# A change to a kernel

A Trainium2 kernel in Tile. Each change is traced through the code before it is run; then its result is given, and at the end why.

## The inputs

From the reference program:

~~~python
D_MODEL = 1024
BATCH = 1
SEQ = 512
DEPTH = 1
DEC_BATCH = 8
DEC_SEQ = 1
PAST_LEN = 1024
PAGE_SIZE = 128
ATT_GROUPS = ((128, 1), (512, 4), (2048, 16))
N_GROUPS = 3
ATT_HEADS = 8
ATT_HEAD_DIM = 64
ATT_WIDTH = N_GROUPS * ATT_HEADS * ATT_HEAD_DIM
ATT_OUT = ATT_HEADS * ATT_HEAD_DIM
HG_HEADS = 8
HG_DK = 128
HG_DV = D_MODEL // HG_HEADS
HG_CHUNK = 64
PEER_HEADS = 8
PEER_KEYS = 128
PEER_EXPERTS = PEER_KEYS * PEER_KEYS
PEER_TOPK = 16
PEER_QDIM = 256
PEER_HALF = PEER_QDIM // 2
PEER_BLOCK = 256
EPS = 1e-6
IN_SPLITS = (ATT_WIDTH, ATT_WIDTH, ATT_WIDTH, HG_HEADS * HG_DK, HG_HEADS * HG_DK, HG_HEADS * HG_DV, HG_HEADS * HG_DV, D_MODEL, D_MODEL)
IN_WIDTH = sum(IN_SPLITS)
IN_OFFSETS = tuple(int(o) for o in np.cumsum(IN_SPLITS)[:-1])
kernel_name = 'hybrid_dilswa_hgrn2_peer_step'
_drawn_inputs = setup_inputs
def setup_inputs(seed: int = 0) -> dict:
    key = jax.random.key(seed)
    ks = iter(jax.random.split(key, 32))
    def nrm(shape, scale=1.0):
        return jax.random.normal(next(ks), shape, jnp.float32) * scale
    def gain(shape):
        return 1.0 + 0.02 * jax.random.normal(next(ks), shape, jnp.float32)
    kv_tail = (2, ATT_HEADS, ATT_HEAD_DIM)
    return {
        'x_prompt': nrm((BATCH, SEQ, D_MODEL)),
        'x_sample': nrm((DEC_BATCH, DEC_SEQ, D_MODEL)),
        'cache_kv_w128': nrm((DEPTH, DEC_BATCH, min(ATT_GROUPS[0][0], PAST_LEN)) + kv_tail),
        'cache_kv_w512': nrm((DEPTH, DEC_BATCH, min(ATT_GROUPS[1][0], PAST_LEN)) + kv_tail),
        'cache_kv_w2048': nrm((DEPTH, DEC_BATCH, min(ATT_GROUPS[2][0], PAST_LEN)) + kv_tail),
        'state_hgrn': nrm((DEPTH, DEC_BATCH, HG_HEADS, HG_DK, HG_DV), 0.5),
        'c_prompt': nrm((BATCH, D_MODEL)),
        'c_sample': nrm((DEC_BATCH, D_MODEL)),
        'w_ada': nrm((DEPTH, D_MODEL, 6 * D_MODEL), 0.5 * D_MODEL ** -0.5),
        'b_ada': nrm((DEPTH, 6 * D_MODEL), 0.02),
        'norm1_w': gain((DEPTH, D_MODEL)),
        'norm2_w': gain((DEPTH, D_MODEL)),
        'w_in': nrm((DEPTH, D_MODEL, IN_WIDTH), D_MODEL ** -0.5),
        'q_norm_w': gain((DEPTH, ATT_HEAD_DIM)),
        'k_norm_w': gain((DEPTH, ATT_HEAD_DIM)),
        'hg_lb_logits': nrm((DEPTH + 1, HG_HEADS * HG_DK)),
        'hg_norm_w': gain((DEPTH, HG_DV)),
        'w_br_a': nrm((DEPTH, ATT_OUT, D_MODEL), ATT_OUT ** -0.5),
        'w_br_b': nrm((DEPTH, HG_HEADS * HG_DV, D_MODEL), (HG_HEADS * HG_DV) ** -0.5),
        'w_o': nrm((DEPTH, D_MODEL, D_MODEL), D_MODEL ** -0.5),
        'w_peer_q': nrm((DEPTH, D_MODEL, PEER_HEADS * PEER_QDIM), D_MODEL ** -0.5),
        'peer_subkeys': nrm((DEPTH, 2, PEER_KEYS, PEER_HALF), PEER_HALF ** -0.5),
        'peer_u': nrm((DEPTH, PEER_EXPERTS, D_MODEL), D_MODEL ** -0.5),
        'peer_v': nrm((DEPTH, PEER_EXPERTS, D_MODEL), PEER_HEADS ** -0.5),
    }
def setup_inputs(seed=0):
    import zlib
    import numpy as np
    out = dict(_drawn_inputs(seed))
    spreads = {}
    factors = {'cache_kv_w128': 5.661,
     'cache_kv_w512': 5.106,
     'cache_kv_w2048': 7.142,
     'norm1_w': 2.874,
     'norm2_w': 18.774,
     'q_norm_w': 8.0,
     'k_norm_w': 4.185,
     'hg_norm_w': 8.0}
    for name, (base, spread) in spreads.items():
        noise = np.random.default_rng([zlib.crc32(name.encode()), seed]).standard_normal(out[name].shape)
        drawn = base * np.exp(spread * noise) if base else spread * noise
        out[name] = __import__('jax').numpy.asarray(drawn.astype(out[name].dtype))
    for name, factor in factors.items():
        out[name] = (out[name] * factor).astype(out[name].dtype)
    return out
~~~

## The kernel

This version passes the check below. Parts that the changes do not touch are left out, as marked.

~~~python
from contextlib import ExitStack
from functools import partial
import numpy as np
import concourse.bass as bass
import concourse.tile as tile
from concourse import mybir
from concourse.masks import make_identity
from concourse._compat import with_exitstack
F32 = mybir.dt.float32
F32R = mybir.dt.float32r
BF16 = mybir.dt.bfloat16
I32 = mybir.dt.int32
U32 = mybir.dt.uint32
U8 = mybir.dt.uint8
AF = mybir.ActivationFunctionType
ALU = mybir.AluOpType
AX = mybir.AxisListType
PSUM = bass.MemoryType.PSUM
DRAM = bass.MemoryType.DRAM
P = 128
D = 1024
KC = D // P
NT = 512
NS = 8
N = NT + NS
NH = N // 2
EPS = 1e-6
NEG = -1.0e30
LEVELS = (64, 32, 16, 8, 4, 2, 1)
NGE = 20
NB = 3 * P
NCAND = 4 * 16 + 12 * 4
GI = 4
RAW = 4
LAG = 4
GT = ((), (0,), (1,), (2,), (3,), (4,), (5,), (6,7))
AT = (0, 0, 1, 1, 1, 1, 1, 1)
AH = (0, 1, 2)
def shape_constants():
    j = np.arange(P)
    t = np.arange(NT)
    m0 = np.full((P, 4, NT), NEG, np.float32)
    for r in range(4):
        d = (r + 4 * j)[:, None] - t[None, :]
        m0[:, r][(d >= 0) & (d <= 128)] = 0.0
    d = j[:, None] - j[None, :]
    m12 = np.full((P, 2, P), NEG, np.float32)
    m12[:, 0][d >= 0] = 0.0
    m12[:, 1][(d >= 0) & (d % 4 == 0)] = 0.0
    lv = np.zeros((P, len(LEVELS) + 2, 64), np.float32)
    s = j[:, None]
    for i, L in enumerate(LEVELS):
        q = j[j // L % 2 == 1][None, :]
        lv[:, i] = (s // (2 * L) == q // (2 * L)) & (s // L % 2 == 0)
    lv[:, -2:] = (s == j[None, :]).reshape(P, 2, 64)
    reset = np.ones((P, NT), np.float32)
    reset[:, ::P] = 0.0
    iota = np.broadcast_to(np.arange(P, dtype=np.float32), (P, P)).copy()
    bd = np.zeros((P, P), np.float32)
    bd[:64, :64] = bd[64:, 64:] = 1.0 / 64
    return {"m0": m0.reshape(P, -1), "m12": m12.reshape(P, -1), "lv": lv.reshape(P, -1),
            "reset": reset, "iota": iota, "bd": bd}
@with_exitstack
def layer(ctx, tc, A, O, K):
    nc = tc.nc
    act, dve, pool, pe, dma, dma2 = nc.scalar, nc.vector, nc.gpsimd, nc.tensor, nc.sync, nc.sync
    cp = ctx.enter_context(tc.tile_pool(name="cp", bufs=1))
    dr = ctx.enter_context(tc.tile_pool(name="dr", bufs=1, space=DRAM))
    ident = cp.tile([P, P], F32, name="ident")
    make_identity(nc, ident)
    eps = cp.tile([P, 1], F32, name="eps")
    pool.memset(eps, EPS)
    ones_d = cp.tile([P, P], F32, name="ones_d")
    pool.memset(ones_d, 1.0 / D)
    iota = cp.tile([P, P], F32, name="iota")
    cols = cp.tile([P, 84], F32, name="cols")
    modsT = cp.tile([P, 48, 10], F32, name="modsT")
    c20 = cp.tile([P, KC, 20], F32R, name="c20")
    a1 = cp.tile([P, KC, 9], F32, name="a1")
    a2 = cp.tile([P, KC, 9], F32, name="a2")
    lb = cp.tile([P, 8], F32, name="lb")
    oml = cp.tile([P, 8], F32, name="oml")
    wq8 = cp.tile([P, 1], F32, name="wq8")
    d_x = dr.tile([P, KC, N], F32, name="d_x")
    d_s = dr.tile([KC, 2, P, N], F32, name="d_s")
    d_q = dr.tile([NS, 3, 512], F32, name="d_q")
    d_kv = dr.tile([NS, 3, 2, 512], F32, name="d_kv")
    d_hv = dr.tile([8, NS, P], F32, name="d_hv")
    d_h2 = dr.tile([NS, D], F32, name="d_h2")
    d_si = dr.tile([NS, 8, 16], I32, name="d_si")
    d_sg = dr.tile([NS, 8, 16], F32, name="d_sg")
    d_G = dr.tile([NB // 32, P, P * 32], F32, name="d_G")
    def col(i):
        return cols[:, i:i + 1]
    C_B, C_N1, C_N2, C_L0, C_L1, C_Q, C_K, C_HG = 0, 48, 56, 64, 72, 80, 81, 82
    def split(hi, lo, src, eng=None):
        act.activation(hi, src, AF.Copy)
        return (eng or dve).tensor_tensor(out=lo, in0=src, in1=hi.bitcast(F32), op=ALU.subtract)
    pP = ctx.enter_context(tc.tile_pool(name="pP", bufs=2, space=PSUM))
    pA = ctx.enter_context(tc.tile_pool(name="pA", bufs=4, space=PSUM))
    wp = ctx.enter_context(tc.tile_pool(name="wp", bufs=3, side="right"))
    yb = ctx.enter_context(tc.tile_pool(name="yb", bufs=1, side="right"))
    mix = ExitStack()
    xp = mix.enter_context(tc.tile_pool(name="xp", bufs=1, side="right"))
    hs_ = ExitStack()
    fp = hs_.enter_context(tc.tile_pool(name="fp", bufs=1))
    def bank(name="pa"):
        return pA.tile([P, 512], F32, tag="pa", name=name)
    def pair_bank():
        return pP.tile([P, 2, 512], F32, tag="pp", name="pp")
    def half(ps):
        return ps[:, :, :NH]
    def two(t):
        return t.rearrange("p (s n) -> p s n", s=2)
    def yblk(name):
        return yb.tile([P, N], F32, tag="yb", name=name, bufs=6)
    def wtile(tag, dt, bufs=3):
        return wp.tile([P, KC * P], dt, tag=tag, name=tag, bufs=bufs)
    def wload(src, kc, width, eng=None):
        raw = wtile("raw", F32, RAW)
        r = raw[:, :kc * width].rearrange("p (k c) -> p k c", k=kc)
        dma.dma_start(r, src.rearrange("(k p) c -> p k c", p=P))
        hi, lo = wtile("whi", F32R), wtile("wlo", F32R)
        n = kc * width
        split(hi[:, :n], lo[:, :n], raw[:, :n], eng)
        return [x[:, :n].rearrange("p (k c) -> p k c", k=kc) for x in (hi, lo)]
    def proj(src, kc, xhi, xlo, eng=None):
        whi, wlo = wload(src, kc, P, eng)
        ps = pair_bank()
        for k in range(kc):
            first, last = k == 0, k == kc - 1
            for w, x, n in ((whi, xhi, 0), (whi, xlo, 1), (wlo, xhi, 2)):
                for s in range(2):
                    pe.matmul(ps[:, s, :NH], w[:, k, :], x[:, k, s * NH:(s + 1) * NH],
                              start=first and n == 0, stop=last and n == 2)
        return ps
    def mods(lo_s, hi_s):
        for s in range(lo_s, hi_s):
            pb = pair_bank()
            ps, pt = pb[:, 0], pb[:, 1]
            for k2 in range(2):
                whi, wlo = wload(A["w_ada"][0, k2 * 512:(k2 + 1) * 512, s * 256:(s + 1) * 256], 4, 256)
                for k in range(4):
                    kk = k2 * 4 + k
                    pe.matmul(ps[0:20, :256], c20[:, kk, :], whi[:, k, :], start=kk == 0, stop=False)
                    pe.matmul(ps[0:10, :256], c20[:, kk, 0:10], wlo[:, k, :], start=False, stop=kk == 7)
            mrow = yblk("mrow")[:20, :256]
            act.activation(mrow, ps[0:20, :256], AF.Copy)
            for i in range(2):
                pe.transpose(out=pt[:, i * 20:i * 20 + 20], in_=mrow[:, i * P:(i + 1) * P], identity=ident[:20, :20])
            p3 = pt[:, :40].rearrange("p (i n) -> p i n", i=2)
            m3 = modsT[:, 2 * s:2 * s + 2]
            dve.tensor_tensor(out=m3, in0=p3[:, :, 0:10], in1=cols[:, 2 * s:2 * s + 2, None].to_broadcast([P, 2, 10]), op=ALU.add)
            dve.tensor_tensor(out=m3, in0=p3[:, :, 10:20], in1=m3, op=ALU.add)
    def gain(a, sc0, w0):
        dve.scalar_tensor_tensor(out=a, in0=modsT[:, sc0:sc0 + 8, 0:9], scalar=1.0,
                                 in1=cols[:, w0:w0 + 8, None].to_broadcast([P, 8, 9]),
                                 op0=ALU.add, op1=ALU.mult)
    def rms_bc(src):
        ps = pair_bank()
        for c in range(KC):
            sq = yblk("sq")
            act.activation(sq, src[:, c], AF.Square)
            for s in range(2):
                pe.matmul(ps[:, s, :NH], ones_d, sq[:, s * NH:(s + 1) * NH], start=c == 0, stop=c == KC - 1)
        rs = yblk("rs")
        act.activation(two(rs), half(ps), AF.Sqrt, bias=eps)
        dve.reciprocal(rs, rs)
        return rs
    def modulate(src, rs, a, sh0, hi, lo, hs, each=None):
        dve.tensor_tensor(out=hs, in0=src[:, :, NT:], in1=rs[:, None, NT:].to_broadcast([P, KC, NS]), op=ALU.mult)
        dve.tensor_mul(hs, hs, a[:, :, 1:9])
        dve.tensor_add(hs, hs, modsT[:, sh0:sh0 + 8, 1:9])
        split(hi[:, :, NT:], lo[:, :, NT:], hs)
        for c in range(KC):
            t = yblk("t")
            dve.tensor_mul(t[:, :NT], src[:, c, :NT], rs[:, :NT])
            dve.tensor_scalar(t[:, :NT], t[:, :NT], a[:, c, 0:1], modsT[:, sh0 + c, 0:1], op0=ALU.mult, op1=ALU.add)
            split(hi[:, c, :NT], lo[:, c, :NT], t[:, :NT], pool if c % 2 else dve)
            if each:
                each(c, t)
    hT_hi = fp.tile([P, KC, N], F32R, name="hT_hi")
    hT_lo = fp.tile([P, KC, N], F32R, name="hT_lo")
    with tc.tile_pool(name="st", bufs=1) as st:
        xT = st.tile([P, KC, N], F32, name="xT")
        rows = st.tile([84, P], F32, name="rows")
# ... lines 187 to 195 left out
        c10 = st.tile([10, D], F32, name="c10")
# ... lines 197 to 199 left out
        x_tm = st.tile([P, 4, D], F32, name="x_tm")
        xs = st.tile([NS, D], F32, name="xs")
# ... lines 202 to 205 left out
        pc = bank()
        pe.transpose(out=pc[:, :84], in_=rows, identity=ident[:84, :84])
        dve.tensor_copy(cols, pc[:, :84])
        dve.tensor_scalar(wq8, col(C_Q), 0.125, None, op0=ALU.mult)
        sg = st.tile([10, D], F32, name="sg")
# ... lines 211 to 213 left out
        for c in range(KC):
            pe.transpose(out=pc[:, c * 10:c * 10 + 10], in_=sg[:, c * P:(c + 1) * P], identity=ident[:10, :10])
        cT = st.tile([P, KC, 10], F32, name="cT")
        dve.tensor_copy(cT, pc[:, :80].rearrange("p (c n) -> p c n", n=10))
        act.activation(c20[:, :, 0:10], cT, AF.Copy)
        dve.tensor_tensor(out=c20[:, :, 10:20], in0=cT, in1=c20[:, :, 0:10].bitcast(F32), op=ALU.subtract)
        mx = st.tile([P, 8], F32, name="mx")
        e0 = st.tile([P, 8], F32, name="e0")
        e1 = st.tile([P, 8], F32, name="e1")
# ... lines 223 to 232 left out
        gain(a1, 8, C_N1)
        for c in range(KC):
            pt = bank("px")
            for i in range(4):
                pe.transpose(out=pt[:, i * P:(i + 1) * P], in_=x_tm[:, i, c * P:(c + 1) * P], identity=ident)
            act.activation(xT[:, c, :NT], pt, AF.Copy)
        pt = bank("px")
        for c in range(KC):
            pe.transpose(out=pt[:, c * 8:c * 8 + 8], in_=xs[:, c * P:(c + 1) * P], identity=ident[:NS, :NS])
        dve.tensor_copy(xT[:, :, NT:], pt[:, :64].rearrange("p (c n) -> p c n", n=8))
        dma2.dma_start(d_x, xT)
        rs = rms_bc(xT)
        hs = st.tile([P, KC, NS], F32, name="hs")
        modulate(xT, rs, a1, 0, hT_hi, hT_lo, hs)
    att = xp.tile([P, 4, N], F32, name="att")
    hg = xp.tile([P, KC, N], F32, name="hg")
    ph_ = ExitStack()
    hb = ph_.enter_context(tc.tile_pool(name="hb", bufs=1))
    def hblk(name):
        return hb.tile([P, N], F32, tag="hb", name=name, bufs=12)
    def wcol(c0):
        return A["w_in"][0, :, c0:c0 + P]
    def norm_bc(x, lhsT, pl):
        sq = pl("sq")
        act.activation(sq, x, AF.Square)
        rs = pl("rs")
        for s in range(2):
            ps = bank("pn")
            pe.matmul(ps[:, :NH], lhsT, sq[:, s * NH:(s + 1) * NH], start=True, stop=True)
            act.activation(rs[:, s * NH:(s + 1) * NH], ps[:, :NH], AF.Sqrt, bias=eps)
        dve.reciprocal(rs, rs)
        return rs
    def r4(t):
        return t[:, :NT].rearrange("p (j r) -> p r j", r=4)
    with tc.tile_pool(name="at", bufs=2) as at:
        m0 = at.tile([P, 4, NT], BF16, name="m0", bufs=1)
        m12 = at.tile([P, 256], F32, name="m12", bufs=1)
        bd = at.tile([P, P], F32, name="bd", bufs=1)
        pool.dma_start(m0, K["m0"].rearrange("p (r s) -> p r s", r=4))
        dma2.dma_start(m12, K["m12"])
        dma2.dma_start(bd, K["bd"])
        kvp = (O["kv128_p"], O["kv512_p"], O["kv2048_p"])
        kvs = (O["kv128_s"], O["kv512_s"], O["kv2048_s"])
        for hp in range(4):
            q, k, v, vtm = {}, {}, {}, {}
            h2 = slice(2 * hp, 2 * hp + 2)
            for g in range(3):
                for t, dst, w in ((0, q, wq8), (1, k, col(C_K)), (2, v, None)):
                    ps = proj(wcol(t * 1536 + g * 512 + hp * P), KC, hT_hi, hT_lo)
                    x = at.tile([P, N], F32, tag="qkv", name="x", bufs=15)
                    act.activation(two(x), half(ps), AF.Copy)
                    if w is not None:
                        rs = norm_bc(x, bd, lambda n: at.tile([P, N], F32, tag=n, name=n, bufs=2))
                        dve.scalar_tensor_tensor(out=x, in0=x, scalar=w, in1=rs, op0=ALU.mult, op1=ALU.mult)
                    dst[g] = x
                vt = at.tile([P, 4, P], F32, tag=f"vt{g}", name="vt", bufs=1)
                pv = bank("pv")
                for r in range(4):
                    pe.transpose(out=pv[:, r * P:(r + 1) * P],
                                 in_=v[g][:, r * P:(r + 1) * P] if g == 0 else r4(v[g])[:, r], identity=ident)
                act.activation(vt.rearrange("p r c -> p (r c)"), pv, AF.Copy)
                vtm[g] = vt
                kt = at.tile([P, 4, P], F32, tag="kt", name="kt", bufs=1)
                pk = bank("pk")
                if g == 0:
                    pe.transpose(out=pk[:, :P], in_=k[g][:, 3 * P:4 * P], identity=ident)
                    dve.tensor_copy(kt[:, 0], pk[:, :P])
                    dma2.dma_start(kvp[g][0, 0, :, 0, h2, :], kt[:, 0].rearrange("p (h e) -> p h e", h=2))
                    dma2.dma_start(kvp[g][0, 0, :, 1, h2, :], vt[:, 3].rearrange("p (h e) -> p h e", h=2))
                else:
                    for r in range(4):
                        pe.transpose(out=pk[:, r * P:(r + 1) * P], in_=r4(k[g])[:, r], identity=ident)
                    dve.tensor_copy(kt.rearrange("p r c -> p (r c)"), pk)
                    for i, src in ((0, kt), (1, vt)):
                        dma2.dma_start(kvp[g][0, 0, :, i, h2, :].rearrange("(j r) h e -> j r (h e)", r=4), src)
                pq = bank("pq")
                for i, src in enumerate((q[g], k[g], v[g])):
                    pe.transpose(out=pq[:NS, i * P:(i + 1) * P], in_=src[:, NT:], identity=ident)
                qt = at.tile([NS, 3, P], F32, tag="qt", name="qt", bufs=2)
                dve.tensor_copy(qt.rearrange("p i c -> p (i c)"), pq[:NS, :3 * P])
                dma2.dma_start(d_q[:, g, hp * P:(hp + 1) * P], qt[:, 0])
                dma2.dma_start(d_kv[:, g, :, hp * P:(hp + 1) * P], qt[:, 1:3])
                dma2.dma_start(kvs[g][0, :, 0, :, h2, :].rearrange("b i h e -> b i (h e)"), qt[:, 1:3])
            for r in range(4):
                po = bank("po")
                for hh in range(2):
                    b = slice(64 * hh, 64 * hh + 64)
                    s0, s1 = bank("s0"), bank("s1")
                    pe.matmul(s0, r4(q[0])[b, r], k[0][b, :NT], start=True, stop=True)
                    for g in (1, 2):
                        pe.matmul(s1[:, (g - 1) * P:g * P], r4(q[g])[b, r], r4(k[g])[b, r], start=True, stop=True)
                    sm = at.tile([P, 768], F32, tag="sm", name="sm")
                    st4 = at.tile([P, 4], F32, tag="st4", name="st4", bufs=4)
                    dve.tensor_tensor_reduce(sm[:, :512], s0, m0[:, r], 1.0, NEG, op0=ALU.add, op1=ALU.max,
                                             accum_out=st4[:, 0:1])
                    dve.tensor_tensor_reduce(sm[:, 512:], s1[:, :256], m12, 1.0, NEG, op0=ALU.add, op1=ALU.max,
                                             accum_out=st4[:, 1:2])
                    dve.tensor_scalar(st4[:, 2:3], st4[:, 0:1], st4[:, 1:2], -1.0, op0=ALU.max, op1=ALU.mult)
                    act.activation(sm, sm, AF.Exp, bias=st4[:, 2:3], accum_out=st4[:, 3:4])
                    rl = at.tile([P, 1], F32, tag="rl", name="rl", bufs=4)
                    dve.reciprocal(rl, st4[:, 3:4])
                    dve.tensor_scalar(sm, sm, rl, None, op0=ALU.mult)
                    pt = at.tile([P, 768], F32, tag="pt", name="pt")
                    t0, t1 = bank("t0"), bank("t1")
                    for c in range(4):
                        pe.transpose(out=t0[:, c * P:(c + 1) * P], in_=sm[:, c * P:(c + 1) * P], identity=ident)
                    for c in range(2):
                        pe.transpose(out=t1[:, c * P:(c + 1) * P], in_=sm[:, (4 + c) * P:(5 + c) * P], identity=ident)
                    act.activation(pt[:, :512], t0, AF.Copy)
                    dve.tensor_copy(pt[:, 512:], t1[:, :256])
                    for c in range(6):
                        vv = vtm[0][:, c] if c < 4 else vtm[c - 3][:, r]
                        pe.matmul(po[b, :P], vv[:, b], pt[:, c * P:(c + 1) * P], start=c == 0, stop=c == 5)
                dve.tensor_copy(r4(att[:, hp])[:, r], po[:, :P])
            if hp == 0:
                mods(8, 24)
                gain(a2, 32, C_N2)
    def decode_attention(da, hp_):
        caches = (A["cache_kv_w128"], A["cache_kv_w512"], A["cache_kv_w2048"])
        dil, nrow = (1, 4, 16), (128, 128, 67)
        def taps(b, i, g, name):
            t = da.tile([P, 512], F32, tag="tap", name=name, bufs=3)
            n = 128 if g < 2 else 64
            src = caches[g][0, b, :, i].rearrange("(t d) h e -> t d (h e)", d=dil[g])[:, 0]
            dma2.dma_start(t[:n], src)
            if g == 2:
                dma2.dma_start(t[64:67], d_kv[b, :, i])
            return t
        sc = da.tile([P, 3, 64], F32, name="sc", bufs=1)
        for b in range(NS):
            for g in range(3):
                kt = taps(b, 0, g, "kt")
                n = nrow[g]
                qb = da.tile([P, 512], F32, tag="qb", name="qb", bufs=2)
                n0 = n if g < 2 else 64
                dma2.dma_start(qb[:n0], d_q[b:b + 1, g].to_broadcast([n0, 512]))
                if g == 2:
                    dma2.dma_start(qb[64:67], d_q[b])
                pr = da.tile([P, 512], F32, tag="pr", name="pr", bufs=1)
                pool.tensor_tensor(out=pr[:n], in0=kt[:n], in1=qb[:n], op=ALU.mult)
                dve.tensor_reduce(out=sc[:n, g, b * 8:b * 8 + 8], in_=pr[:n].rearrange("p (h e) -> p h e", h=8),
                                  op=ALU.add, axis=AX.X)
        pc = bank("pc")
        off = (0, 128, 256)
        for g in range(3):
            pe.transpose(out=pc[:64, off[g]:off[g] + nrow[g]], in_=sc[:nrow[g], g], identity=ident[:nrow[g], :nrow[g]])
        pr = da.tile([64, 323], F32, name="pr2", bufs=1)
        s4 = da.tile([64, 4], F32, name="s4", bufs=1)
        dve.tensor_copy(pr, pc[:64, :323])
        dve.tensor_reduce(out=s4[:, 0:1], in_=pr, op=ALU.max, axis=AX.X)
        dve.tensor_scalar(s4[:, 1:2], s4[:, 0:1], -1.0, None, op0=ALU.mult)
        act.activation(pr, pr, AF.Exp, bias=s4[:, 1:2], accum_out=s4[:, 2:3])
        dve.reciprocal(s4[:, 3:4], s4[:, 2:3])
        dve.tensor_scalar(pr, pr, s4[:, 3:4], None, op0=ALU.mult)
        pc = bank("pc")
        for g in range(3):
            pe.transpose(out=pc[:nrow[g], g * 64:g * 64 + 64], in_=pr[:, off[g]:off[g] + nrow[g]], identity=ident[:64, :64])
        pw = da.tile([P, 3, 64], F32, name="pw", bufs=1)
        for g in range(3):
            dve.tensor_copy(pw[:nrow[g], g], pc[:nrow[g], g * 64:g * 64 + 64])
        pav = bank("pav")
        for b in range(NS):
            vt = [taps(b, 1, g, "vt") for g in range(3)]
            for c in range(4):
                o = (c * 8 + b) * 2
                for g in range(3):
                    n = nrow[g]
                    pe.matmul(pav[:, o:o + 2], vt[g][:n, c * P:(c + 1) * P], pw[:n, g, b * 8 + 2 * c:b * 8 + 2 * c + 2],
                              start=g == 0, stop=g == 2)
        pv4 = pav[:, :64].rearrange("p (c b i) -> p c b i", c=4, b=8)
        for i in range(2):
            e = slice(64 * i, 64 * i + 64)
            dve.tensor_copy(att[e, :, NT:], pv4[e, :, :, i])
    with tc.tile_pool(name="da", bufs=2) as da, tc.tile_pool(name="hgp", bufs=2) as hp_:
        lv = hp_.tile([P, 9 * 64], U8, name="lv", bufs=1)
        reset = hp_.tile([P, NT], BF16, name="reset", bufs=1)
        ones_v = hp_.tile([P, P], F32, name="ones_v", bufs=1)
        pool.memset(ones_v, 1.0 / P)
        pool.dma_start(reset, K["reset"])
        def t2(name, bufs=None):
            return hp_.tile([P, N], F32, tag="t2", name=name, bufs=18)[:, :NT]
        w = hp_.tile([P, 9 * 64], F32, name="w", bufs=1)
        dma2.dma_start(w, K["lv"])
        dve.tensor_copy(lv, w)
        def t128(t):
            return t[:, :NT].rearrange("p (a c) -> p a c", c=P)
        def gates(c):
            for i in range(2):
                ps = proj(wcol(8704 + i * D + c * P), KC, hT_hi, hT_lo)
                y = yblk("y")
                act.activation(two(y), half(ps), AF.Sigmoid)
                dma2.dma_start(d_s[c, i], y)
        for h in range(8):
            if h == 4:
                decode_attention(da, hp_)
            def hcol(i):
                return wcol(4608 + i * D + h * P)
            ps = proj(hcol(1), KC, hT_hi, hT_lo)
            f = hblk("f")
            act.activation(two(f), half(ps), AF.Sigmoid)
            ps = proj(hcol(0), KC, hT_hi, hT_lo)
            q = hblk("q")
            act.activation(two(q), half(ps), AF.Sigmoid)
            dve.tensor_mul(two(q), two(q), half(ps))
            ps = proj(hcol(2), KC, hT_hi, hT_lo)
            v = hblk("v")
            act.activation(two(v), half(ps), AF.Copy)
            ps = proj(hcol(3), KC, hT_hi, hT_lo)
            gg = hblk("gg")
            act.activation(two(gg), half(ps), AF.Sigmoid)
            dve.tensor_mul(two(gg), two(gg), half(ps))
            dve.tensor_scalar(f, f, oml[:, h:h + 1], lb[:, h:h + 1], op0=ALU.mult, op1=ALU.add)
            k = hblk("k")
            dve.tensor_scalar(k, f, -1.0, 1.0, op0=ALU.mult, op1=ALU.add)
            lf = t2("lf", 1)
# ... lines 448 to 458 left out
            for src, dst in ((v, vt), (kd, kt)):
                pt = bank("ptm")
                for i in range(4):
                    pe.transpose(out=pt[:, i * P:(i + 1) * P], in_=src[:, i * P:(i + 1) * P], identity=ident)
                act.activation(dst, pt, AF.Copy)
            ptm = bank("pts")
            pe.transpose(out=ptm[:NS, :P], in_=v[:, NT:], identity=ident)
            vs = hp_.tile([NS, P], F32, tag="vs", name="vs")
            dve.tensor_copy(vs, ptm[:NS, :P])
# ... lines 468 to 478 left out
            dve.tensor_tensor(out=am3, in0=t128(pl), in1=lv[:, None, 448:].to_broadcast([P, 4, P]), op=ALU.mult)
            for i, L in enumerate(LEVELS):
                n = 64 // L
                w = t2("w")
# ... lines 483 to 493 left out
                def halves(t):
                    return t.rearrange("p (a n l) -> p a n l", a=4, l=L)
                mk = lv[:, i * 64:(i + 1) * 64].rearrange("p (n l) -> p n l", l=L)[:, None].to_broadcast([P, 4, n, L])
                out = a4[:, :, 1].rearrange("p (a n) l -> p a n l", a=4)
                dve.copy_predicated(out, mk, halves(pl[:, :256]))
            po = bank("po")
            state = None
            for a in range(4):
                c = slice(a * P, (a + 1) * P)
                pe.matmul(po[:, c], vt[:, c], am[:, c], start=True, stop=a == 0)
                if a:
                    pe.matmul(po[:, c], state, qb[:, c], start=False, stop=True)
                pk = bank("pkv")
                pe.matmul(pk[:, :P], kt[:, c], vt[:, c], start=True, stop=True)
                new = hp_.tile([P, P], F32, tag="state", name="state", bufs=2)
                if a:
                    dve.scalar_tensor_tensor(out=new, in0=state, scalar=eb[:, (a + 1) * P - 1:(a + 1) * P], in1=pk[:, :P],
                                             op0=ALU.mult, op1=ALU.add)
                else:
                    dve.tensor_copy(new, pk[:, :P])
                state = new
            dma2.dma_start(O["hgrn_p"][0, 0, h], state)
            ss = hp_.tile([P, NS, P], F32, tag="ss", name="ss", bufs=1)
            dma2.dma_start(ss, A["state_hgrn"][0, :, h].rearrange("b k v -> k b v"))
            vb = hp_.tile([P, NS, P], F32, tag="vb", name="vb", bufs=1)
# ... lines 519 to 526 left out
            ob = hp_.tile([P, N], F32, tag="t2", name="ob", bufs=18)
            act.activation(ob[:, :NT], po, AF.Copy)
            dve.tensor_copy(ob[:, NT:], pos[:, :NS])
            rs = norm_bc(ob, ones_v, lambda n: hp_.tile([P, N], F32, tag="t2", name=n, bufs=18))
# ... lines 531 to 535 left out
    xp2 = hs_.enter_context(tc.tile_pool(name="xp2", bufs=1))
    yp = mix.enter_context(tc.tile_pool(name="yp", bufs=1, side="right"))
    a_hi = xp2.tile([P, 4, N], F32R, name="a_hi")
    a_lo = xp2.tile([P, 4, N], F32R, name="a_lo")
    g_hi = xp2.tile([P, KC, N], F32R, name="g_hi")
    g_lo = xp2.tile([P, KC, N], F32R, name="g_lo")
    y_hi = yp.tile([P, KC, N], F32R, name="y_hi")
    y_lo = yp.tile([P, KC, N], F32R, name="y_lo")
    for c in range(4):
        split(a_hi[:, c], a_lo[:, c], att[:, c], pool if c % 2 else dve)
    for c in range(KC):
        split(g_hi[:, c], g_lo[:, c], hg[:, c], pool if c % 2 else dve)
    for c in range(KC):
        ys = []
        for i, (w, kc, hi, lo) in enumerate((("w_br_a", 4, a_hi, a_lo), ("w_br_b", 8, g_hi, g_lo))):
            y = yblk("y")
            dma2.dma_start(y, d_s[c, i])
# ... lines 553 to 558 left out
    lp2 = ctx.enter_context(tc.tile_pool(name="lp2", bufs=1))
    h_hi = lp2.tile([P, KC, N], F32R, name="h_hi")
    h_lo = lp2.tile([P, KC, N], F32R, name="h_lo")
    h3 = lp2.tile([P, D], F32, name="h3")
    accs = lp2.tile([P, KC, NS], F32, name="accs")
    sel3 = lp2.tile([P, 3, 8, 16], F32, name="sel3")
    idx3 = lp2.tile([P, P], I32, name="idx3")
    one = lp2.tile([P, 1], F32, name="one")
    pool.memset(one, 1.0)
    idxT = lp2.tile([P, NS], I32, name="idxT")
    sgT = lp2.tile([P, NS], F32, name="sgT")
    dots = lp2.tile([P, NS], F32, name="dots")
    d3 = lp2.tile([P, P], F32, name="d3")
    tks = ExitStack()
    tk = tks.enter_context(tc.tile_pool(name="tk", bufs=1))
    lps = ExitStack()
    lp = lps.enter_context(tc.tile_pool(name="lp", bufs=1))
    xT = lp.tile([P, KC, N], F32, name="x1T")
    dma.dma_start(xT, d_x)
    for c in range(KC):
        ps = proj(A["w_o"][0, :, c * P:(c + 1) * P], KC, y_hi, y_lo)
        y = yblk("y")
        act.activation(two(y), half(ps), AF.Copy)
        dve.scalar_tensor_tensor(out=xT[:, c, :NT], in0=y[:, :NT], scalar=modsT[:, 16 + c, 0:1], in1=xT[:, c, :NT],
                                 op0=ALU.mult, op1=ALU.add)
# ... lines 584 to 587 left out
    ep = early.enter_context(tc.tile_pool(name="ep", bufs=1, side="right"))
    rs = rms_bc(xT)
    hs = lp.tile([P, KC, NS], F32, name="hs")
    p3 = pair_bank()
    def third(c, t):
        pe.transpose(out=p3[:, c // 4, c % 4 * P:(c % 4 + 1) * P], in_=t[:, NB:NT], identity=ident)
    modulate(xT, rs, a2, 24, h_hi, h_lo, hs, third)
    dve.tensor_copy(h3.rearrange("p (s n) -> p s n", s=2), p3)
    dma2.dma_start(d_x, xT)
    h2s = lp.tile([NS, D], F32, name="h2s")
    for i in range(2):
        pt = bank("pt")
        for c in range(4):
            pe.transpose(out=pt[:NS, c * P:(c + 1) * P], in_=hs[:, i * 4 + c], identity=ident)
        dve.tensor_copy(h2s[:, i * 512:(i + 1) * 512], pt[:NS])
    dma2.dma_start(d_h2, h2s)
    lps.close()
    tk1s = ExitStack()
    tk1 = tk1s.enter_context(tc.tile_pool(name="tk1", bufs=1))
    sk = tk1.tile([P, 2, P], F32, name="sk")
    skT = tk.tile([P, 2, P], F32, name="skT")
    dma.dma_start(sk, A["peer_subkeys"][0].rearrange("p k e -> k p e"))
    pt = bank("pt")
    for p in range(2):
        pe.transpose(out=pt[:, p * P:(p + 1) * P], in_=sk[:, p], identity=ident)
    dve.tensor_copy(skT, pt[:, :256].rearrange("q (p k) -> q p k", p=2))
    ut, ges = {}, {}
    def flip(i):
# ... lines 616 to 618 left out
        for c0 in range(0, D, w):
            pt = bank("pt")
            for c in range(0, w, P):
                pe.transpose(out=pt[:, c:c + P], in_=ur[:, c0 + c:c0 + c + P], identity=ident)
            if i <= NGE:
                t = yblk("t")[:, :w]
                act.activation(t, pt, AF.Copy)
                pt = t
            split(u_hi[:, c0:c0 + w], u_lo[:, c0:c0 + w], pt, pool if i <= NGE else dve)
        ut[i] = [x.rearrange("p (k c) -> p k c", k=KC) for x in (u_hi, u_lo)]
    def dense(i):
        u_hi, u_lo = ut.pop(i)
        ph = bank("ph")
        for k in range(KC):
            for n, (w, x) in enumerate(((u_hi, h_hi), (u_hi, h_lo), (u_lo, h_hi))):
                pe.matmul(ph[:, :NB], w[:, k], x[:, k, :NB], start=k == 0 and n == 0, stop=k == KC - 1 and n == 2)
        ges[i] = ge = ep.tile([P, NB], F32, tag="ge", name="ge", bufs=NGE) if i < NGE else yblk("ge")[:, :NB]
        act.activation(ge, ph[:, :NB], AF.Gelu_apprx_tanh)
    done = [0, 0]
    def ahead(n):
        for _ in range(n):
            while done[0] < min(P, done[1] + 2):
                flip(done[0])
                done[0] += 1
            dense(done[1])
            done[1] += 1
    def best16(n, x, vals, idx, size, tag, pools=None):
        y = (pools or tk1).tile([P, size], F32, tag=tag, name="y", bufs=2)
        dve.max(out=vals[:, 0:8], in_=x)
        dve.max_index(out=idx[:, 0:8], in_max=vals[:, 0:8], in_values=x)
        dve.match_replace(out=y[:n], in_to_replace=vals[:, 0:8], in_values=x, imm_value=-3.0e38)
        dve.max(out=vals[:, 8:16], in_=y[:n])
        dve.max_index(out=idx[:, 8:16], in_max=vals[:, 8:16], in_values=y[:n])
    def candidates(out, v1, v2, n, T):
        for a0, na, nb, o in ((0, 4, 16, 0), (4, 12, 4, 64)):
            dve.tensor_tensor(out=out[:, :, o:o + na * nb].rearrange("p t (a b) -> p t a b", b=nb),
                              in0=v1[:, :, a0:a0 + na, None].to_broadcast([n, T, na, nb]),
                              in1=v2[:, :, None, :nb].to_broadcast([n, T, na, nb]), op=ALU.add)
    def resolve(n, H, pos_, ix_, out, pools, bufs):
        pp = pools.tile([P, 2, H, 16], U32, tag=f"pp{H}", name="pp", bufs=bufs)
        pf = pools.tile([P, 4, H, 16], F32, tag=f"pf{H}", name="pf", bufs=bufs)
        far = pools.tile([P, H, 16], U8, tag=f"far{H}", name="far", bufs=bufs)
        dve.tensor_scalar(far[:n], pos_, 64, None, op0=ALU.is_ge)
        for p, (near, away) in enumerate(((4, 2), (15, 3))):
            op = ALU.bitwise_and if p else ALU.logical_shift_right
            e3 = pools.tile([P, H, 16, 16], BF16, tag=f"e3{H}", name="e3", bufs=2 * bufs)
            dve.tensor_scalar(pp[:n, 0], pos_, near, None, op0=op)
            dve.tensor_scalar(pp[:n, 1], pos_, away, None, op0=op)
            dve.tensor_copy(pf[:n, p], pp[:n, 0])
            dve.tensor_scalar(pf[:n, 2], pp[:n, 1], 0.0 if p else -12.0, None, op0=ALU.add)
            dve.copy_predicated(pf[:n, p], far[:n], pf[:n, 2])
            dve.tensor_copy(pf[:n, 3], ix_(p))
# ... lines 671 to 674 left out
    def weights(n, H, top_, out, pools):
        sm = pools.tile([P, 2, H], F32, tag=f"sm{H}", name="sm")
        dve.tensor_tensor(out=out, in0=top_, in1=top_[:, :, 0:1].to_broadcast([n, H, 16]), op=ALU.subtract)
        act.activation(out, out, AF.Exp)
        dve.tensor_reduce(out=sm[:n, 0], in_=out, op=ALU.add, axis=AX.X)
        dve.reciprocal(sm[:n, 1], sm[:n, 0])
        dve.tensor_tensor(out=out, in0=out, in1=sm[:n, 1, :, None].to_broadcast([n, H, 16]), op=ALU.mult)
    sel = tk.tile([P, 3, 4, 8, 16], F32, name="sel")
    top = tk.tile([P, 4, 8, 16], F32, name="top")
    ssel = tk.tile([64, 3, 1, 16], F32, name="ssel")
    qs = tk.tile([P, 2, 8, NS], F32, name="qs")
    sval = tk.tile([64, 2, 16], F32, name="sval")
    six = tk.tile([64, 2, 16], U32, name="six")
    stop_ = tk.tile([64, 1, 16], F32, name="stop_")
    spos = tk.tile([64, 1, 16], U32, name="spos")
    for h in range(8):
        val = tk1.tile([P, 4, 2, 16], F32, tag="val", name="val", bufs=2)
        ix = tk1.tile([P, 4, 2, 16], U32, tag="ix", name="ix", bufs=2)
        pos = tk1.tile([P, 4, 16], U32, tag="pos", name="pos", bufs=2)
        for p in range(2):
            ps = proj(A["w_peer_q"][0, :, (2 * h + p) * P:(2 * h + p + 1) * P], KC, h_hi, h_lo, pool)
            q = yblk("q")
            act.activation(two(q), half(ps), AF.Copy)
            dve.tensor_copy(qs[:, p, h], q[:, NT:])
            pt = bank("pt")
            for t in range(4):
                pe.matmul(pt[:, t * P:(t + 1) * P], q[:, t * P:(t + 1) * P], skT[:, p], start=True, stop=True)
            sc = tk1.tile([P, NT], F32, tag="sc", name="sc", bufs=2)
            act.activation(sc, pt, AF.Copy)
            for t in range(4):
                best16(P, sc[:, t * P:(t + 1) * P], val[:, t, p], ix[:, t, p], P, "y1")
        cand = tk1.tile([P, 4, NCAND], F32, tag="cand", name="cand", bufs=2)
# ... lines 707 to 715 left out
    def gather(tab, idx):
        t = sp.tile([P, D], F32, tag="gat", name="gat", bufs=6)
        pool.indirect_dma_start(out=t, out_offset=None, in_=A[tab][0], in_offset=bass.IndirectOffsetOnAxis(ap=idx, axis=0))
        return t
    def chosen_rows():
        dve.scalar_tensor_tensor(out=idx3, in0=sel3[:, 1].rearrange("p h k -> p (h k)"), scalar=128.0,
                                 in1=sel3[:, 2].rearrange("p h k -> p (h k)"), op0=ALU.mult, op1=ALU.add)
        pt = bank("pt")
        for p in range(2):
            pe.matmul(pt[:64, p * P:(p + 1) * P], qs[:, p].rearrange("e h b -> e (h b)"), skT[:, p], start=True, stop=True)
        sc = tk.tile([P, 2 * P], F32, name="sc")
        act.activation(sc[:64], pt[:64, :256], AF.Copy)
        for p in range(2):
            best16(64, sc[:64, p * P:(p + 1) * P], sval[:, p], six[:, p], P, "s1", tk)
        cand = tk.tile([P, 1, NCAND], F32, name="scand")
# ... lines 731 to 734 left out
        sidx = tk.tile([64, 16], I32, name="sidx")
# ... lines 736 to 741 left out
    with tc.tile_pool(name="gp", bufs=1) as gp:
        for t in range(3):
# ... lines 744 to 746 left out
            for i in range(3):
                pe.transpose(out=pt[:, i * P:(i + 1) * P], in_=sel[:, i, t].rearrange("p h k -> p (h k)"), identity=ident)
            selT = tk.tile([P, 3, P], F32, tag="selT", name="selT", bufs=2)
            act.activation(selT.rearrange("p i n -> p (i n)"), pt[:, :384], AF.Copy)
            for b0 in range(0, P, 32):
                stage = gp.tile([P, P, 32], F32, tag="stage", name="stage", bufs=2)
                for n0 in range(0, 32, 8):
                    pg = pair_bank().rearrange("p s n -> p (s n)")
                    for j in range(8):
                        n = b0 + n0 + j
                        oa = gp.tile([P, P], F32, tag="oa", name="oa", bufs=16)
                        ob = gp.tile([P, P], F32, tag="ob", name="ob", bufs=16)
# ... lines 759 to 762 left out
                        elif who == "p":
                            pool.tensor_scalar(ob, iota, selT[:, 1, n:n + 1], None, op0=ALU.is_equal)
                        else:
                            act.activation(ob, iota, AF.Abs, bias=selT[:, 1, n:n + 1], scale=-1.0)
                            act.activation(ob, ob, AF.Relu, bias=one, scale=-1.0)
                        pe.matmul(pg[:, j * P:(j + 1) * P], oa, ob, start=True, stop=True)
                    act.activation(stage[:, :, n0:n0 + 8].rearrange("p i n -> p n i"), pg.rearrange("p (n i) -> p n i", n=8), AF.Copy)
                if b0 // 32 in AH:
                    ahead(1)
# ... lines 772 to 777 left out
    def later(f, lag=LAG):
        pend.append(f)
        while len(pend) > lag:
            pend.pop(0)()
    def samples():
        def dot(b, ug, hb):
            dve.scalar_tensor_tensor(out=hb, in0=ug, scalar=1.0, in1=hb, op0=ALU.mult, op1=ALU.mult,
                                     accum_out=dots[:, b:b + 1])
        def weigh():
            act.activation(dots, dots, AF.Gelu_apprx_tanh)
            dve.tensor_mul(dots, dots, sgT)
        def add(b, vg):
            pacc = bank("pacc")
            for c in range(KC):
                pe.matmul(pacc[:, c:c + 1], vg[:, c * P:(c + 1) * P], dots[:, b:b + 1], start=True, stop=True)
            dve.tensor_copy(accs[:, :, b], pacc[:, :KC])
        for b in range(NS):
            hb = sp.tile([P, D], F32, tag="gat", name="hb", bufs=6)
# ... lines 796 to 803 left out
    def last_tile():
        junk = sp.tile([P, D], BF16, name="junk", bufs=1)
        nb = 16
        def dot(s, ug):
            dve.scalar_tensor_tensor(out=junk, in0=ug, scalar=1.0, in1=h3, op0=ALU.mult, op1=ALU.mult,
                                     accum_out=d3[:, s:s + 1])
            if s % nb == nb - 1:
                sl = slice(s + 1 - nb, s + 1)
                act.activation(d3[:, sl], d3[:, sl], AF.Gelu_apprx_tanh)
                dve.tensor_mul(d3[:, sl], d3[:, sl], g3[:, sl])
        def add(s, vg):
            if s == 0:
                dve.tensor_scalar(acc3, vg, d3[:, 0:1], None, op0=ALU.mult)
            else:
                dve.scalar_tensor_tensor(out=acc3, in0=vg, scalar=d3[:, s:s + 1], in1=acc3, op0=ALU.mult, op1=ALU.add)
        for su in range(P + nb + LAG):
# ... lines 820 to 826 left out
    def chain():
        yield from samples()
        yield from last_tile()
    sparse = chain()
    n_sparse = 2 * NS + P + 16 + LAG
    vp = ctx.enter_context(tc.tile_pool(name="vp", bufs=2))
    acc = vp.tile([P, KC, NB], F32, name="acc", bufs=1)
    def b32(t):
        return t.rearrange("p (b n) -> p b n", n=32)
    cs, vs, gts = {}, {}, {}
    CL = dve
    def hidden(i):
        ge = ges.pop(i)
        g = i // GI
        if i % GI == 0:
            gts[g] = vp.tile([P, NB // 32, GI * 32], F32, tag="gt", name="gt", bufs=2)
            dma.dma_start(gts[g], d_G[:, :, i * 32:(i + GI) * 32].rearrange("b p x -> p b x"))
        dve.tensor_mul(b32(ge), b32(ge), gts[g][:, :, (i % GI) * 32:(i % GI + 1) * 32])
        c_hi = vp.tile([P, NB], F32R, tag="chi", name="chi", bufs=GI + 1)
        c_lo = vp.tile([P, NB], F32R, tag="clo", name="clo", bufs=GI + 1)
        last = split(c_hi, c_lo, ge, CL)
        if i % 2 == 0:
            vr = vp.tile([P, 2, D], F32, tag="vr", name="vr", bufs=3)
# ... lines 850 to 853 left out
    def out_group(g):
        for c in range(0, KC, 2):
            v_hi = vp.tile([P, GI, 2 * P], F32R, tag="vhi", name="vhi", bufs=2)
            v_lo = vp.tile([P, GI, 2 * P], F32R, tag="vlo", name="vlo", bufs=2)
            for m in range(0, GI, 2):
                last = split(v_hi[:, m:m + 2], v_lo[:, m:m + 2], vs[g][m // 2][:, :, c * P:(c + 2) * P], pool)
            po = pair_bank()
            for j in range(2):
                for m in range(GI):
                    for n, (a, b) in enumerate(((0, 0), (0, 1), (1, 0))):
                        pe.matmul(po[:, j, :NB], (v_hi, v_lo)[a][:, m, j * P:(j + 1) * P], cs[g][m][b],
                                  start=m == 0 and n == 0, stop=m == GI - 1 and n == 2)
            if g == 0:
                dve.tensor_copy(acc[:, c:c + 2], po[:, :, :NB])
            else:
                dve.tensor_tensor(out=acc[:, c:c + 2], in0=po[:, :, :NB], in1=acc[:, c:c + 2], op=ALU.add)
            if c in (2, 6):
                advance(last)
    started = False
    steps = [0, 0]
    def advance(ins):
        if started:
            steps[0] += 1
            with tc.issue_after(ins.ins):
                while steps[1] < n_sparse and steps[1] < n_sparse * steps[0] / n_steps:
                    next(sparse, None)
                    steps[1] += 1
    n_steps = (P - 6 - NGE) * 3 // 2
    for i in range(P):
# ... lines 883 to 886 left out
        if i == NGE:
            early.close()
            sp = ctx.enter_context(tc.tile_pool(name="sp", bufs=1, side="right"))
            acc3 = sp.tile([P, D], F32, name="acc3")
# ... lines 891 to 894 left out
    for c in range(KC):
        x = sp.tile([P, D], F32, tag="gat", name="x", bufs=6)
        dma.dma_start(x[:, :N], d_x[:, c])
        pt = bank("pt")
        pe.transpose(out=pt[:, :P], in_=acc3[:, c * P:(c + 1) * P], identity=ident)
        g2 = modsT[:, 40 + c, 0:1]
        dve.scalar_tensor_tensor(out=x[:, NB:NT], in0=pt[:, :P], scalar=g2, in1=x[:, NB:NT], op0=ALU.mult, op1=ALU.add)
# ... lines 902 to 904 left out
        pt = bank("pt")
        for t in range(4):
            pe.transpose(out=pt[:, t * P:(t + 1) * P], in_=x[:, t * P:(t + 1) * P], identity=ident)
        yo = wtile("raw", F32, RAW)
        act.activation(yo[:, :NT], pt, AF.Copy)
        ps = bank("ps")
        pe.transpose(out=ps[:NS, :P], in_=x[:, NT:N], identity=ident)
        dve.tensor_copy(yo[:NS, NT:NT + P], ps[:NS, :P])
        cc = slice(c * P, (c + 1) * P)
        dma.dma_start(O["y_prompt"][0, :, cc].rearrange("(t p) d -> p t d", p=P), yo[:, :NT].rearrange("p (t d) -> p t d", t=4))
        dma.dma_start(O["y_sample"][:, 0, cc], yo[:NS, NT:NT + P])
_INS = ["x_prompt", "x_sample", "cache_kv_w128", "cache_kv_w512", "cache_kv_w2048", "state_hgrn", "c_prompt", "c_sample",
        "w_ada", "b_ada", "norm1_w", "norm2_w", "w_in", "q_norm_w", "k_norm_w", "hg_lb_logits", "hg_norm_w", "w_br_a",
        "w_br_b", "w_o", "w_peer_q", "peer_subkeys", "peer_u", "peer_v"]
_OUTS = [("y_prompt", (1, 512, 1024)), ("y_sample", (8, 1, 1024)), ("kv128_p", (1, 1, 128, 2, 8, 64)),
# ... lines 920 to 922 left out
def kernel(**inputs):
    import concourse.bacc as _bacc
    from concourse.bass_utils import run_bass_kernel_spmd as _run
    nc = _bacc.Bacc("TRN2", target_bir_lowering=False, num_devices=1)
    arrays, A, O, K = {}, {}, {}, {}
    for name in _INS:
        a = np.ascontiguousarray(inputs[name])
        arrays["in_" + name] = a
        A[name] = nc.dram_tensor("in_" + name, a.shape, mybir.dt.from_np(a.dtype), kind="ExternalInput").ap()
    for name, a in shape_constants().items():
        arrays["c_" + name] = a
        K[name] = nc.dram_tensor("c_" + name, a.shape, mybir.dt.from_np(a.dtype), kind="ExternalInput").ap()
    for name, shape in _OUTS:
        O[name] = nc.dram_tensor("out_" + name, shape, F32, kind="ExternalOutput").ap()
# ... lines 937 to 941 left out
~~~

## The check

Each version is built for the chip and then run in the instruction-level simulator with its race detector on. The run must end, and the outputs must be finite and agree with the reference within bounds. A version can fail by a data race, a semaphore race, a deadlock, NaN or inf, wrong values, a read of memory that it has not written, or a refusal by the build. The simulator fills memory that was never written with NaN and refuses most reads of bytes that still belong to an earlier tile. Tile gives a tile its slot at its first write; tiles of one tag take their slots in the order in which the code first writes them, while other ready work may be reordered; a deadlock over slots is found when the kernel is built. The race detector takes semaphore waits and drains, with what follows from them, as order. Queue order serves between TensorE's matmuls and transposes, except in the row-tile case below; on another engine it does not order a compute instruction's write after an earlier compute instruction's read, whatever the distance. It also counts as data races, when nothing orders them, two engines on one PSUM bank and 32-partition quadrant, reads included; two matmuls from different row tiles of one tiling mode into one bank and quadrant; and two Pool instructions in which different Q7 cores both read or both write the same 16 partitions, the cores being counted from each operand's start partition. A wait on an engine's compute instruction covers its earlier compute instructions. Most reads of SBUF or PSUM bytes last written under another tensor's name are refused, padding included.

## Change 1, to the kernel above

~~~diff
--- before.py
+++ after.py
@@ -31,6 +31,7 @@
 NB = 3 * P
 NCAND = 4 * 16 + 12 * 4
 GI = 4
+SPANS = ((0, 0, 64, 256), (0, 32, 96, 320), (64, 64, 128, 416), (96, 96, 128, 480))
 RAW = 4
 LAG = 4
 GT = ((), (0,), (1,), (2,), (3,), (4,), (5,), (6,7))
@@ -332,17 +333,18 @@
                     rl = at.tile([P, 1], F32, tag="rl", name="rl", bufs=4)
                     dve.reciprocal(rl, st4[:, 3:4])
                     dve.tensor_scalar(sm, sm, rl, None, op0=ALU.mult)
-                    pt = at.tile([P, 768], F32, tag="pt", name="pt")
-                    t0, t1 = bank("t0"), bank("t1")
-                    for c in range(4):
-                        pe.transpose(out=t0[:, c * P:(c + 1) * P], in_=sm[:, c * P:(c + 1) * P], identity=ident)
+                    pt = at.tile([P, 512], F32, tag="pt", name="pt")
+                    t0 = bank("t0")
                     for c in range(2):
-                        pe.transpose(out=t1[:, c * P:(c + 1) * P], in_=sm[:, (4 + c) * P:(5 + c) * P], identity=ident)
-                    act.activation(pt[:, :512], t0, AF.Copy)
-                    dve.tensor_copy(pt[:, 512:], t1[:, :256])
-                    for c in range(6):
-                        vv = vtm[0][:, c] if c < 4 else vtm[c - 3][:, r]
-                        pe.matmul(po[b, :P], vv[:, b], pt[:, c * P:(c + 1) * P], start=c == 0, stop=c == 5)
+                        pe.transpose(out=t0[:, c * P:(c + 1) * P], in_=sm[:, (4 + c) * P:(5 + c) * P], identity=ident)
+                    for c, (k0, j0, j1, o) in enumerate(SPANS):
+                        pe.transpose(out=t0[:, o:o + j1 - k0], in_=sm[k0:j1, c * P:(c + 1) * P],
+                                     identity=ident[k0:j1, k0:j1])
+                    act.activation(pt, t0, AF.Copy)
+                    for c in range(2):
+                        pe.matmul(po[b, :P], vtm[c + 1][:, r, b], pt[:, c * P:(c + 1) * P], start=c == 0, stop=False)
+                    for c, (k0, j0, j1, o) in enumerate(SPANS):
+                        pe.matmul(po[b, j0:j1], vtm[0][:, c, b], pt[:, o + j0 - k0:o + j1 - k0], start=False, stop=c == 3)
                 dve.tensor_copy(r4(att[:, hp])[:, r], po[:, :P])
             if hp == 0:
                 mods(8, 24)
~~~

### Trace

1. The diff, hunk by hunk.
- Hunk 1 adds `SPANS`, four tuples (k0, j0, j1, o).
- Hunk 2 shrinks `pt` (pool `at`, tag "pt") from [128, 768] to [128, 512] and drops the bank `t1` (tag "pa").
- The transposes of `sm[:, 512:768]` now go to `t0[:, 0:256]`. The four group-0 transposes take partition slices `sm[k0:j1]` with `ident[k0:j1, k0:j1]` and go to `t0[:, o:o + j1 - k0]`.
- One ScalarE copy of the whole of `t0` replaces the ScalarE copy and the VectorE copy.
- The six matmuls into `po[b]` become two full-width ones and four narrow ones into `po[b, j0:j1]`.

2. Do the spans hold every non-zero probability? The mask is `d = (r + 4 * j) - t` with `(d >= 0) & (d <= 128)`, where partition j of `sm` is query r + 4j. For key block c, t runs over 128c..128c+127, so the query lies in 128c..128c+255 and j in 32c..32c+63.
- c=0: j 0..63, span 0:64.
- c=1: j 32..95, span 32:96.
- c=2: j 64..127, span 64:128.
- c=3: j 96..127, span 96:128.
Outside these ranges the score is about -1e30. The diagonal d = 0 is always unmasked, so the row maximum is finite and `Exp` sends the masked entries to zero. The skipped products contribute nothing.

3. Does every column of `t0` get written before `act.activation(pt, t0, AF.Copy)` reads all 512?
- Groups 1 and 2: columns 0:128 and 128:256.
- c=0: `sm[0:64]`, columns 256:320.
- c=1: `sm[0:96]`, columns 320:416.
- c=2: `sm[64:128]`, columns 416:480.
- c=3: `sm[96:128]`, columns 480:512.
The ranges abut and end at 512 fp32, which is one 2 KiB bank. Each input has 128 free columns, so each output fills all 128 partitions. No byte of `t0` is left from an earlier tile.

4. Do the matmuls read the right columns of `pt`? The slice is `pt[:, o + j0 - k0:o + j1 - k0]`.
- c=0: 256:320, queries 0..63, into `po[b, 0:64]`.
- c=1: 352:416. Column 320+x holds query x, so these are queries 32..95, into `po[b, 32:96]`.
- c=2: 416:480, queries 64..127, into `po[b, 64:128]`.
- c=3: 480:512, queries 96..127, into `po[b, 96:128]`.
The stationary operand `vtm[0][:, c, b]` is the old `vv[:, b]` for c < 4. `vtm[c + 1][:, r, b]` for c = 0, 1 is the old `vtm[c - 3][:, r]` for c = 4, 5, paired with `sm[:, 512:640]` and `sm[:, 640:768]`. Widths and pairings agree.

5. Does the accumulation in `po` stay right? The first matmul has `start=c == 0` and writes `po[b, :P]`, all 128 columns of two quadrants. The Trainium skill, "PSUM — Partial Sum Buffer", states that such a matmul clears the written-bits of the bank on the quadrants it writes and sets them on its columns, and that later matmuls add where the bit is set. All five followers fall inside columns 0:128, so they add. For hh=1 the start touches quadrants 2 and 3 only, leaving the result of hh=0 alone. The same page gives the last-matmul flag no observable effect, so `stop=c == 3` on a narrow write changes no value. All six matmuls contract over partitions 0..127 in queue order.

6. Are the new transpose operands legal? The Trainium skill, "TensorE: Matmul & The Clock Gate", states that the row position of a tile follows the partition at which the operands start, at 0, 32, 64 or 96. The starts are 0, 0, 64 and 96, and data and identity start on the same partition in each case. The c=1 span starts at k0 = 0 with 96 rows, so no 64-row operand starts at partition 32. `ident[k0:j1, k0:j1]` is a diagonal block and so an identity of the right size. The placement rule is met.

7. Are the six TensorE writes into the single bank `t0` ordered? A transpose is a matmul, and its contraction runs over the partitions of `in_`.
- The first two use 128 rows from partition 0.
- c=0 uses 64 rows from partition 0: the row tile at 0 of a 64-row tiling.
- c=1 uses 96 rows from partition 0, more than a 64-row tile holds, so the full array.
- c=2 uses 64 rows from partition 64: the row tile at 64 of the same 64-row tiling as c=0.
- c=3 uses 32 rows from partition 96, a 32-row tiling, alone in that mode.
So c=0 and c=2 are different row tiles of one tiling mode. Both write bank `t0` on all four quadrants, at columns 256:320 and 416:480. The Trainium skill, "PSUM — Partial Sum Buffer", states that different row tiles may not use one bank at the same time, that software must synchronise them, and that disjoint columns in one bank and quadrant still collide.

8. What stands between c=0 and c=2? Only the c=1 transpose, a TensorE instruction in the same queue. All three read `sm` after the same `dve.tensor_scalar(sm, sm, rl, ...)`, so the wait for that VectorE write comes ahead of the first transpose and gives no order among them. They belong to one tile, for which Tile gives two TensorE writes queue order only. The check accepts queue order between TensorE's matmuls and transposes except across row tiles of one tiling mode in one bank and quadrant, and counts semaphore waits and drains as order. No printed line puts either between c=0 and c=2. The pair is unordered on the first trip, hp=0, r=0, hh=0, and on all 32 trips up to hp=3, r=3, hh=1.

9. Do the other row-tiled matmuls meet this fault? The score matmuls use `b` = 0:64 for hh=0 and 64:128 for hh=1. Each hh takes its own `s0` and `s1`. A reused slot is released by a VectorE or ScalarE reader that waited on a later TensorE instruction, which covers the earlier ones. That chain also orders a new `t0` after the earlier tile in its slot.

10. Slots of tag "pa", four in all. Per hh the tiles are `po`, `s0`, `s1`, `t0`: four, against five before. For hh=1, `s0` and `s1` take slots freed by the two `tensor_tensor_reduce` reads, and `t0` one freed by the ScalarE copy, none of which needs a later allocation. There is no cycle over slots. SBUF use falls by 1 KiB per slot of "pt".

11. The removed `dve.tensor_copy(pt[:, 512:], t1[:, :256])` takes with it a VectorE wait on the `t1` transposes and a TensorE wait on VectorE. `sm` is next written by VectorE in a slot whose release depends on all its readers, so Tile emits that wait anew. `t0` now has ScalarE as its only reader.

12. The partly omitted functions (chosen_rows, flip, hidden, kernel, last_tile, resolve, samples) hold no line that decides this change.

13. Weighing. Coverage, indices, accumulation, operand placement and slots all close. The one open fault is the pair of 64-row transposes from partitions 0 and 64 into bank `t0`, separated only by a full-array transpose. It does not depend on data or schedule and is met on the first attention trip. The remaining doubt is whether the detector lets the intervening change of tiling mode stand as order; the stated rule names only waits and drains. The forecast is a data race on the PSUM bank.

Verdict before the run: it fails with a data race (chance of passing: 27 in 100).

### Result

The version failed with a data race.

~~~text
PsumBankConflict: PSUM bank conflict (core 0): PE WRITE(t0_1270) and the earlier PE WRITE(t0_1270) both use PSUM bank 7, partitions 0-31, and nothing orders them: the earlier instruction is PE instruction #747 and engine PE is only synchronized with PE instructions through #722. PSUM collision: two Tensor Engine matmuls from different row tiles (stationary operands at SBUF partitions 0 and 64, tiling mode 64x128) write the same PSUM bank quadrant (partitions 0-127 and 0-127) without ordering. The PE array runs different row tiles of one tiling mode concurrently; on trn2 this is NRT error 1004 (PSUM_COLLISION) at 4 or more fp32 columns per matmul and silently wrong sums at 1-2 columns.
Prior Instruction I-1273 :  PE Matmult out=[dt.float32@t0_1270_set+256:[[512, 128], [1, 64]]] in=[dt.float32@ident_60_set:[[128, 64], [1, 64]], dt.float32@sm_1260_set:[[768, 64], [1, 128]]] start_tensor_calc=True stop_tensor_calc=True is_transpose=True tile_size=(64, 128) tile_position=(0, 0) 
Current Instruction I-1275 :  PE Matmult out=[dt.float32@t0_1270_set+416:[[512, 128], [1, 64]]] in=[dt.float32@ident_60_set+8256:[[128, 64], [1, 64]], dt.float32@sm_1260_set+49408:[[768, 64], [1, 128]]] start_tensor_calc=True stop_tensor_calc=True is_transpose=True tile_size=(64, 128) tile_position=(64, 0) 
~~~

## Trying a fix

Steps 7 and 8 found this fault. I-1273 is the c=0 transpose, 64 rows at partition 0, into `t0` from column 256. I-1275 is c=2, 64 rows at partition 64, from column 416. Both are in bank 7; PE is synchronised only through #722, before #747.

~~~diff
--- before.py
+++ after.py
@@ -335,11 +335,13 @@
                     dve.tensor_scalar(sm, sm, rl, None, op0=ALU.mult)
                     pt = at.tile([P, 512], F32, tag="pt", name="pt")
-                    t0 = bank("t0")
+                    t0, t1 = bank("t0"), bank("t1")
                     for c in range(2):
                         pe.transpose(out=t0[:, c * P:(c + 1) * P], in_=sm[:, (4 + c) * P:(5 + c) * P], identity=ident)
                     for c, (k0, j0, j1, o) in enumerate(SPANS):
-                        pe.transpose(out=t0[:, o:o + j1 - k0], in_=sm[k0:j1, c * P:(c + 1) * P],
+                        tb, o0 = (t0, o) if c < 2 else (t1, o - 416)
+                        pe.transpose(out=tb[:, o0:o0 + j1 - k0], in_=sm[k0:j1, c * P:(c + 1) * P],
                                      identity=ident[k0:j1, k0:j1])
-                    act.activation(pt, t0, AF.Copy)
+                    act.activation(pt[:, :416], t0[:, :416], AF.Copy)
+                    dve.tensor_copy(pt[:, 416:], t1[:, :96])
                     for c in range(2):
                         pe.matmul(po[b, :P], vtm[c + 1][:, r, b], pt[:, c * P:(c + 1) * P], start=c == 0, stop=False)
~~~

The two 64-row tiles now write different banks. In `t1` only c=2 and c=3 meet, which have different tiling modes. The copies read exactly the written columns, 0:416 and 0:96, and `pt` keeps its layout. The second bank restores the kernel's earlier allocation order `s0`, `s1`, `t0`, `t1`, `po` over four slots, which built before. The narrow spans and matmuls stay. The main remaining risk is a fault in the narrow matmuls into `po` that the first one hid. Chance of passing: 90 in 100.

The patched version passed the check.

The run confirms that `t0` and `t1` keep the 64-row tiles apart, that 32-row c=3 may follow c=2 in `t1`, and that the narrow matmuls into `po` give values within bounds; the patched version was not run on a chip. The patch cures the fault. It gives up the single bank and the single copy: each hh again takes four tiles of tag "pa" beside the `po` that both hh of one r share, and the VectorE copy returns.

## Why change 1 failed

The rule comes from the message and from the page cited in step 7: different row tiles of one tiling mode must not write one bank and quadrant without synchronisation, even at disjoint columns. Before the change every transpose here used all 128 rows of `sm`, so queue order sufficed.

A chip would be harmed if the two writes overlap in time. Whether they overlap with the 96-row transpose between them was not run on a chip.

The trace in hindsight. Steps 7 and 8 decided it, and they hold. The doubt in step 13 is settled: the detector does not count the 96-row transpose between the two as order. Step 7 inferred the tiling modes; the message confirms those of c=0 and c=2. The run of the failing version stopped at this pair and so left c=3 untested. The patched version keeps c=3 as a 32-row transpose from partition 96 in one bank with c=2, and the check accepts both its start partition and the shared bank. The index and accumulation checks of steps 2, 4 and 5 carry over to the patched version unchanged, since `pt` keeps its layout. Step 10 counts `po` once per hh, but `po = bank("po")` stands outside the hh loop, so one r takes seven tiles of tag "pa" in the change and nine before it. The patched version takes nine again.

To carry over. When transposes or matmuls are narrowed to partition slices and packed into one PSUM tile, list the start partition and row count of each one's inputs: two of the same tiling mode in different row tiles must write different banks or different 32-partition quadrants, or have a semaphore wait or a drain order them. Disjoint columns, or another matmul between them, do not serve.
